# A change to a kernel

A Trainium2 kernel in raw Bass. Each change is traced through the code before it is run; then its result is given, and at the end why.

## The inputs

From the reference program:

~~~python
D_MODEL = 1024
BATCH = 1
SEQ = 512
DEPTH = 1
DEC_BATCH = 8
DEC_SEQ = 4
PAST_LEN = 256
PAGE_SIZE = 128
HEAD_DIM = 64
H_A = 6
H_B = 6
C_GROUPS = 4
C_GROUP_DIM = 64
W_A = H_A * HEAD_DIM
W_B = H_B * HEAD_DIM
W_C = C_GROUPS * C_GROUP_DIM
MIX_WIDTH = W_A + W_B + W_C
IN_WIDTH = 3 * W_A + 3 * W_B + 2 * W_C
MOBA_BLOCK = 256
MOBA_TOPK = 3
MOBA_QBLOCK = 64
SB_QBLOCK = 128
CHUNK = 128
D_FF = 4 * D_MODEL
DEEPNORM_ALPHA = (2 * DEPTH) ** 0.25
DEEPNORM_BETA = (8 * DEPTH) ** -0.25
LN_EPS = 1e-5
kernel_name = 'hymba_moba_stickbreak_gmlp_deepnorm_step'
_drawn_inputs = setup_inputs
def setup_inputs(seed: int = 0) -> dict:
    key = jax.random.key(seed)
    ks = jax.random.split(key, 24)
    n_pages = PAST_LEN // PAGE_SIZE
    n_used = DEC_BATCH * n_pages
    n_pool = n_used + n_used // 4
    f32 = jnp.float32
    nrm = lambda k, shape, s: jax.random.normal(k, shape, f32) * s
    cshape = (DEPTH, n_pool, PAGE_SIZE, H_A, HEAD_DIM)
    cshape_b = (DEPTH, n_pool, PAGE_SIZE, H_B, HEAD_DIM)
    page_table = jax.random.permutation(ks[6], n_pool)[:n_used].astype(jnp.int32).reshape(DEC_BATCH, n_pages)
    w_in = nrm(ks[7], (DEPTH, D_MODEL, IN_WIDTH), D_MODEL ** -0.5)
    col = jnp.arange(IN_WIDTH)
    is_value = ((col >= 2 * W_A) & (col < 3 * W_A)) | ((col >= 3 * W_A + 2 * W_B) & (col < 3 * W_A + 3 * W_B))
    w_in = w_in * jnp.where(is_value, DEEPNORM_BETA, 1.0).astype(f32)
    return {
        'x_prompt': nrm(ks[0], (BATCH, SEQ, D_MODEL), 1.0),
        'x_sample': nrm(ks[1], (DEC_BATCH, DEC_SEQ, D_MODEL), 1.0),
        'cache_k_a': nrm(ks[2], cshape, 1.0),
        'cache_v_a': nrm(ks[3], cshape, 1.0),
        'cache_k_b': nrm(ks[4], cshape_b, 1.0),
        'cache_v_b': nrm(ks[5], cshape_b, 1.0),
        'page_table': page_table,
        'ln_in_g': 1.0 + nrm(ks[8], (D_MODEL,), 0.02),
        'ln_in_b': nrm(ks[9], (D_MODEL,), 0.02),
        'w_in': w_in,
        'w_out': nrm(ks[10], (DEPTH, MIX_WIDTH, D_MODEL), MIX_WIDTH ** -0.5 * DEEPNORM_BETA),
        'w_spatial': nrm(ks[11], (DEPTH, C_GROUPS, CHUNK, CHUNK), CHUNK ** -0.5),
        'b_spatial': 1.0 + nrm(ks[12], (DEPTH, C_GROUPS, CHUNK), 0.1),
        'ln_c_g': 1.0 + nrm(ks[13], (DEPTH, C_GROUPS, C_GROUP_DIM), 0.02),
        'ln_c_b': nrm(ks[14], (DEPTH, C_GROUPS, C_GROUP_DIM), 0.02),
        'ln1_g': 1.0 + nrm(ks[15], (DEPTH, D_MODEL), 0.02),
        'ln1_b': nrm(ks[16], (DEPTH, D_MODEL), 0.02),
        'w_ff1': nrm(ks[17], (DEPTH, D_MODEL, D_FF), D_MODEL ** -0.5 * DEEPNORM_BETA),
        'w_ff2': nrm(ks[18], (DEPTH, D_FF, D_MODEL), D_FF ** -0.5 * DEEPNORM_BETA),
        'ln2_g': 1.0 + nrm(ks[19], (DEPTH, D_MODEL), 0.02),
        'ln2_b': nrm(ks[20], (DEPTH, D_MODEL), 0.02),
    }
def setup_inputs(seed=0):
    import zlib
    import numpy as np
    out = dict(_drawn_inputs(seed))
    spreads = {}
    factors = {'b_spatial': 2.86,
     'ln_c_b': 2.917,
     'ln1_g': 7.824,
     'ln1_b': 7.8,
     'ln2_g': 8.055,
     'ln2_b': 8.361}
    for name, (base, spread) in spreads.items():
        noise = np.random.default_rng([zlib.crc32(name.encode()), seed]).standard_normal(out[name].shape)
        drawn = base * np.exp(spread * noise) if base else spread * noise
        out[name] = __import__('jax').numpy.asarray(drawn.astype(out[name].dtype))
    for name, factor in factors.items():
        out[name] = (out[name] * factor).astype(out[name].dtype)
    return out
~~~

## The kernel

This version passes the check below. Parts that the changes do not touch are left out, as marked.

~~~python
from contextlib import ExitStack
import numpy as np
from concourse import mybir
ALU = mybir.AluOpType
ACT = mybir.ActivationFunctionType
AX_X = mybir.AxisListType.X
F32 = mybir.dt.float32
F32R = mybir.dt.float32r
I32 = mybir.dt.int32
P = 128
D_MODEL = 1024
KT = D_MODEL // P
SEQ = 512
NB = 8
NQ = 4
NS = NB * NQ
T = SEQ + NS
QT = SEQ // P
CUT = NS + 2 * P
WIDE = (T - CUT, CUT)
SAMPLES, PROMPT = slice(0, NS), slice(NS, T)
HD = 64
H = 6
PAIRS = H // 2
W_ATT = H * HD
GROUPS = 4
W_C = GROUPS * HD
PAST = 256
PAGE = 128
PAGES = PAST // PAGE
# ... lines 31 to 37 left out
assert max(SEQ, PAST + NQ) <= 2 * MOBA_BLOCK and MOBA_TOPK >= 2
SLOPES = [0.25, 0.0625, 0.015625, 0.00390625, 0.5, 0.125]
NEG = -1e30
SK = PAST + NS
IN_UNITS = 22
OUT_UNITS = D_MODEL // P
FG = 4
NG = D_FF // (P * FG)
FF_UNITS = 2 * NG * FG
UNITS = IN_UNITS + OUT_UNITS + FF_UNITS
# ... lines 48 to 54 stand in the diff
Y_ORDER = (0, 1, QT, 2, 3)
def tile_cols(t):
    return SAMPLES if t == QT else slice(NS + P * t, NS + P * (t + 1))
def _pack(*sizes):
    at, out = 0, {}
    for name, cols in sizes:
        out[name] = (at, cols)
        at += cols
    return out, at
# ... lines 64 to 69 stand in the diff
                 k_a_sample, v_a_sample, k_b_sample, v_b_sample, v_c_sample):
    n_pool = cache_k_a.shape[0]
    key_pages = (cache_k_a, cache_k_b)
    value_pages = [c.rearrange("l n p h d -> (l n) p (h d)") for c in (cache_v_a, cache_v_b)]
    x_rows = [x_prompt[0, t * P:(t + 1) * P, :] for t in range(QT)]
# ... lines 75 to 80 left out
    with ExitStack() as ctx:
        def sb(name, shape, dt=F32, to=None):
            return (to or ctx).enter_context(nc.sbuf_tensor(name, shape, dt))
        def sem(name):
            return ctx.enter_context(nc.semaphore(name))
        cst = sb("cst", [P, CONSTS])
        h_hi = sb("h_hi", [P, KT, T], F32R)
        h_lo = sb("h_lo", [P, KT, T], F32R)
        m_hi = sb("m_hi", [P, KT, T], F32R)
        m_lo = sb("m_lo", [P, KT, T], F32R)
        w_raw = sb("w_raw", [P, STAGE, KT * P])
        w_hi = sb("w_hi", [P, RING, KT * P], F32R)
        w_lo = sb("w_lo", [P, RING, KT * P], F32R)
        lnp = sb("lnp", [P, 4, KT])
        eps = sb("eps", [P, 1])
        warm = sb("warm", [P, 1])
        qbd = [sb(f"qbd{y}", [P, NB, PAIRS, 32]) for y in range(2)]
        dist_r = sb("dist_r", [P, SEQ], F32R)
        sid_r = sb("sid_r", [P, H, P], F32R)
# ... lines 100 to 108 stand in the diff
        ph = ExitStack()
        xin = sb("xin", [P, QT + 1, D_MODEL], to=ph)
        x_n = sb("x_n", [P, KT, T], to=ph)
        dist = sb("dist", [P, SEQ], to=ph)
# ... lines 113 to 116 left out
        x_sh = sb("x_sh", [P, QT + 1], to=ph)
        ph.close()
        after_x = ExitStack()
        z_c = sb("z_c", [P, 4, T], to=after_x)
# ... lines 121 to 141 stand in the diff
        vsq = sb("vsq", [P, QT + 1, W_C], to=sa)
        v_s = sb("v_s", [P, 4, (QT + 1) * GROUPS], to=sa)
        lnc = sb("lnc", [P, 2, W_C], to=sa)
# ... lines 145 to 158 stand in the diff
        mean_b = sb("mean_b", [P, T], to=ff)
        sd_b = sb("sd_b", [P, T], to=ff)
        rstd_b = sb("rstd_b", [P, T], to=ff)
        sq = sb("sq", [P, KT, CUT], to=ff)
        r_sum = sb("r_sum", [P, T], to=ff)
        sq_sum = sb("sq_sum", [P, T], to=ff)
        relu = sb("relu", [P, FG, T], to=ff)
        hid = sb("hid", [P, 2, T], to=ff)
        wo = ExitStack()
        wo_hi = sb("wo_hi", [P, OUT_UNITS - RING, KT * P], F32R, to=wo)
        wo_lo = sb("wo_lo", [P, OUT_UNITS - RING, KT * P], F32R, to=wo)
# ... lines 170 to 178 left out
        acc = ctx.enter_context(nc.psum_tensor("acc", [P, 4, 512], F32))
        s_bank = [ctx.enter_context(nc.psum_tensor(f"s_bank{j}", [P, 512], F32)) for j in range(2)]
        t_bank = ctx.enter_context(nc.psum_tensor("t_bank", [P, 512], F32))
        o_bank = ctx.enter_context(nc.psum_tensor("o_bank", [P, 512], F32))
# ... lines 183 to 188 stand in the diff
        x_loaded = [sem(f"x_loaded{j}") for j in range(QT + 1)]
        const_loaded, const2_loaded, s_const_loaded = sem("const_loaded"), sem("const2_loaded"), sem("s_const_loaded")
        pages_loaded = sem("pages_loaded")
        x_stat = sem("x_stat")
# ... lines 193 to 202 left out
        hi_done, lo_done = sem("hi_done"), sem("lo_done")
# ... lines 204 to 211 left out
        kv_out = [sem(f"kv_out{j}") for j in range(2)]
        s_ready = sem("s_ready")
        row_maxed, max_ready = sem("row_maxed"), sem("max_ready")
        p_written = sem("p_written")
        rsum_inverted = sem("rsum_inverted")
        stick_left = sem("stick_left")
        p_scaled = sem("p_scaled")
        pt_ready, pt_read = sem("pt_ready"), sem("pt_read")
        o_ready = sem("o_ready")
        mhi_ready, m_ready = sem("mhi_ready"), sem("m_ready")
        gelu_done = sem("gelu_done")
        vt_ready, vt_read = sem("vt_ready"), sem("vt_read")
        vt_zero, wbd_zero = sem("vt_zero"), sem("wbd_zero")
        v_steps, v_sq = sem("v_steps"), sem("v_sq")
        g_loaded, wsp_ready = sem("g_loaded"), sem("wsp_ready")
        mix_ready = sem("mix_ready")
# ... lines 228 to 234 stand in the diff
        s_stick_left = sem("s_stick_left")
        s_scaled = sem("s_scaled")
        s_probs_turned, s_probs_copied = sem("s_probs_turned"), sem("s_probs_copied")
        s_values_done = sem("s_values_done")
# ... lines 239 to 264 left out
        def xt_banks(k):
            a, b = ((acc[:, 2, :], acc[:, 3, :]), (t_bank[:, :], o_bank[:, :]))[k % 2]
            return a[:, 0:SEQ], b[:, 0:NS]
        def out_bank(q):
            return acc[:, (q + 2) % 4, 0:WIDE[OUT_ORDER[q][0]]]
        def item(n):
            i, s = divmod(n, 8)
            return i, s, s // 2, s % 2, P * (s // 2 + 1)
        OWN = (slice(0, HD), slice(HD, P))
        Q_PARTS = (slice(0, 2 * P), slice(2 * P, SEQ))
# ... lines 275 to 278 left out
        def y_banks(o):
            return ((s_bank[0][:, :], s_bank[1][:, :]), (t_bank[:, :], o_bank[:, :]),
                    (acc[:, 2, :], acc[:, 3, :]))[o % 3]
        def last_bank(q):
            return acc[:, q % (4 if q < KT else 2), 0:WIDE[1 - q // KT]]
        TURNS = [(0, 0), (0, 1), (1, 0), (1, 1), (2, 0), (2, 1), (3, 0), (4, 0), (3, 1), (4, 1)]
# ... lines 285 to 291 stand in the diff
        MLP_HEAD = [("up", 0), ("up", 1), ("down", 0)]
        MLP_BODY = [("up", 2), ("down", 1), ("up", 3), ("down", 2)]
        MLP_ROUNDS = (NG - 2) // 2
        MLP_TAIL = [("last", NG - 1)]
        UPS, DOWNS = FG, KT
        FF0 = IN_UNITS + OUT_UNITS
        def act_reads(n):
            return min(n, IN_UNITS)
        def dve_reads(n):
            return min(n, IN_UNITS) + 2 * max(0, n - IN_UNITS)
        OUT_ORDER = [(0, m) for m in range(RING)] + [(1, 0)] + [(0, m) for m in range(RING, KT)] \
# ... lines 303 to 320 left out
        def _(sp):
            at, n = CONST["ident"]
            for t in X_ORDER[:2]:
                sp.dma_start(x_rows_sb(t), x_rows[t]).then_inc(x_loaded[t], 16)
            sp.dma_start(cst[:, at:at + n], consts[:, at:at + n]).then_inc(const_loaded, 16)
            sp.dma_start(lnp[:, :, :], ln_cols).then_inc(const_loaded, 16)
            for t in X_ORDER[2:]:
                sp.dma_start(x_rows_sb(t), x_rows[t]).then_inc(x_loaded[t], 16)
            def load_unit(u, slot, count):
                if count is not None:
                    sp.wait_ge(lo_done, count)
                sp.dma_start(w_raw[:, slot, :], weights[u]).then_inc(w_loaded[slot], 16)
            def load_first(u):
                load_unit(u, u % STAGE, u - STAGE + 1 if u >= STAGE else None)
            def load_keys(n):
# ... lines 336 to 342 stand in the diff
            sp.dma_start(dist[:, :], consts[:, CONSTS:CONSTS + SEQ]).then_inc(const2_loaded, 16)
# ... lines 344 to 350 stand in the diff
            for n in range(2):
                load_keys(n)
            for u in range(8, IN_UNITS + 1):
                load_first(u)
            sp.wait_ge(p_written, 8 * (2 * PAIRS - 1))
            sp.wait_ge(kv_turned, 3 * (2 * PAIRS - 1))
            sp.wait_ge(z_copied, 2 * PAIRS - 1)
            for n in range(2, 4):
# ... lines 359 to 387 stand in the diff
                for j in range(FG):
                    load_unit(c["unit"] + j, (FF0 + j) % STAGE, c["unit"] + (j - STAGE + 1))
            mlp(sp, segment)
            for j, row in enumerate((ln2_g, ln2_b)):
                sp.dma_start(ln2[:, j, :], row.to_broadcast([P, D_MODEL])).then_inc(ln2_loaded, 16)
            def store(o, j, done, count):
                t = Y_ORDER[o]
                dst = y_prompt[0, P * t:P * (t + 1), :] if t < QT else y_sample.rearrange("b t d -> (b t) d")
                sp.wait_ge(done, count)
                sp.dma_start(dst[:, 512 * j:512 * (j + 1)],
# ... lines 398 to 405 left out
            sp.wait_ge(y_written, 16 * 2 * (QT + 1))
            for j in range(2):
                sp.wait_ge(kv_out[j], 16 * 6)
            sp.wait_ge(samples_written, 16 * 5)
        @block.gpsimd
        def _(pool):
            def lo_part(slot, stage, u):
                pool.wait_ge(hi_done, u + 1)
                pool.tensor_tensor(w_lo[:, slot, :], w_raw[:, stage, :],
                                   w_hi[:, slot, :].bitcast(F32), ALU.subtract).then_inc(lo_done, 1)
# ... lines 416 to 433 left out
            def keep_samples(i):
                y, p = divmod(i, PAIRS)
# ... lines 436 to 439 left out
                for h in range(2):
                    r = slice(HD * h, HD * (h + 1))
                    pool.tensor_copy(qbd[y][r, :, p, 8 * p + NQ * h:8 * p + NQ * (h + 1)],
                                     z_q[i % 2][r, SAMPLES].rearrange("d (b q) -> d b q", q=NQ)).then_inc(q_copied, 1)
                    pool.wait_ge(q_copied, 2 * i + h + 1)
                pool.tensor_copy(k_new[y][:, p, :], z_kv[i % 2][:, 0, SAMPLES]).then_inc(z_copied, 1)
# ... lines 446 to 452 stand in the diff
                if u >= 7 and (u - 7) % 3 == 0 and (u - 7) // 3 < 6:
                    pool.wait_ge(lo_done, u + 1)
                    keep_samples((u - 7) // 3)
            pool.wait_ge(m_ready, 6)
            pool.wait_ge(kv_out[0], 16 * 6)
            pool.wait_ge(kv_out[1], 16 * 6)
# ... lines 459 to 461 left out
            for g in range(GROUPS):
                j, g2 = divmod(g, 2)
# ... lines 464 to 466 left out
            for b in range(NB):
                pool.dma_start(wbd[NQ * b:NQ * (b + 1), :, NQ * b:NQ * (b + 1)],
                               w_spatial[0:NQ, :, 0:NQ]).then_inc(g_loaded, 16)
            pool.wait_ge(g_loaded, 16 * (3 + GROUPS + NB))
# ... lines 471 to 473 left out
            for u in range(IN_UNITS + RING, FF0):
                pool.wait_ge(hi_done, u + 1)
                pool.tensor_tensor(wo_lo[:, u - IN_UNITS - RING, :], w_raw[:, u % STAGE, :],
                                   wo_hi[:, u - IN_UNITS - RING, :].bitcast(F32), ALU.subtract).then_inc(lo_done, 1)
            for u in range(FF0, FF0 + RING):
                lo_part(u % RING, u % STAGE, u)
# ... lines 480 to 488 left out
            def segment(kind, par, prev, c):
# ... lines 490 to 492 left out
                for j in range(FG):
                    lo_part((FF0 + j) % RING, (FF0 + j) % STAGE, c["unit"] + j)
# ... lines 495 to 505 left out
        def _(act):
            def hi_part(slot, stage, u, used, loaded):
                if used is not None:
                    act.wait_ge(half_done, used)
                act.wait_ge(w_loaded[stage], loaded)
                act.activation(w_hi[:, slot, :], w_raw[:, stage, :], ACT.Copy).then_inc(hi_done, 1)
            def hi_unit(u):
                hi_part(u % RING, u % STAGE, u, 2 * (u - RING + 1) if u >= RING else None, 16 * (u // STAGE + 1))
            act.wait_ge(zeroed, 1)
            act.activation(warm[:, :], eps[:, :], ACT.Sqrt)
            for o in range(QT + 2):
# ... lines 517 to 524 left out
                elif o:
# ... lines 526 to 531 left out
            for k in range(1, KT, 2):
                act.wait_ge(xt_ready, k + 1)
                for dst, src in zip((PROMPT, SAMPLES), xt_banks(k)):
                    act.activation(x_n[:, k, dst], src, ACT.Identity, bias=lnp[:, 1, k:k + 1],
# ... lines 536 to 542 left out
            def read_half(u):
                i, j = divmod(u, 3)
                act.wait_ge(half_done, 2 * u + 1)
                src = acc[:, 0, 0:WIDE[0]]
                if u >= 18:
                    act.activation(z_c[:, C_TILE[u - 18], halves(0)], src, ACT.Copy).then_inc(acc_act, 1)
# ... lines 549 to 554 left out
                if j == 0:
                    act.activation(z_q[i % 2][:, halves(0)], src, ACT.Copy, scale=SCALE).then_inc(acc_act, 1)
                else:
                    act.activation(z_kv[i % 2][:, j - 1, halves(0)], src, ACT.Copy).then_inc(acc_act, 1)
            def stack_q_hi(i, part):
# ... lines 560 to 562 left out
                if i:
                    act.wait_ge(s_ready, 8 * (i - 1) + 4 * (part + 1))
                for h in range(2):
                    src = z_q[i % 2][OWN[h], NS + cols.start:NS + cols.stop]
                    for order in range(2):
                        act.activation(q_st[OWN[h ^ order], h, order, cols], src, ACT.Copy).then_inc(q_stack_hi, 1)
            def stack_k_hi(i):
                act.wait_ge(acc_act, 3 * i + 2)
                act.wait_ge(acc_dve, 3 * i + 2)
                for h in range(2):
                    act.activation(k_st(i)[OWN[h], h, :], z_kv[i % 2][OWN[h], 0, PROMPT], ACT.Copy).then_inc(k_stack_hi, 1)
            for u in range(3):
                read_half(u)
                hi_unit(u + RING)
# ... lines 577 to 579 left out
                elif u == 1:
                    stack_k_hi(0)
            def probs(n):
                i, s, t, h, L = item(n)
                b = n % 2
                if i < PAIRS:
                    act.wait_ge(max_ready, n + 1)
                else:
                    act.wait_ge(s_ready, n + 1)
                    act.wait_ge(p_scaled, n - 1)
                    act.activation(keep[:, b, 0:L], s_bank[b][:, 0:L], ACT.Sigmoid, scale=-1.0)
                if n >= 3:
                    act.wait_ge(pt_ready, n - 2)
                if i < PAIRS:
                    act.activation(prob[:, n % 3, 0:L], s_bank[b][:, 0:L], ACT.Exp, bias=nmx[:, b:b + 1],
                                   accum_out=rsum[:, b:b + 1]).then_inc(p_written, 1)
                else:
                    act.activation(prob[:, n % 3, 0:L], s_bank[b][:, 0:L], ACT.Sigmoid).then_inc(p_written, 1)
# ... lines 598 to 602 left out
            for n in range(ITEMS + 4):
                i, s = divmod(n, 8)
                if n < ITEMS:
                    probs(n)
                if n < ITEMS and s < 2:
                    act.wait_ge(kv_turned, 3 * i + s + 1)
                    if i >= 2:
                        act.wait_ge(kv_out[i % 2], 32 * (i // 2))
                    y, p = divmod(i, PAIRS)
                    dst = (k_tok, v_tok)[s][i % 2]
                    act.activation(dst[:, :, :], acc[:, 3, :], ACT.Copy).then_inc(kv_act, 1)
                    act.wait_ge(kv_act, 2 * i + s + 1)
                    act.dma_start(kv_prompt[y][s][:, :, P * p:P * (p + 1)], dst[:, :, :]).then_inc(kv_out[i % 2], 16)
                if 2 <= n < ITEMS + 2:
# ... lines 617 to 620 left out
                if n == ITEMS + 1:
# ... lines 622 to 624 left out
                if n < ITEMS:
# ... lines 626 to 629 left out
                    if s in (2, 5, 7):
                        u = 3 * (i + 1) + (2, 5, 7).index(s)
                        hi_unit(u + RING)
                    if i + 1 < 2 * PAIRS and s == 4:
# ... lines 634 to 638 left out
            def s_softmax(g):
# ... lines 640 to 645 left out
                else:
                    act.wait_ge(s_scores_done, g + 1)
                    act.wait_ge(s_scaled, g)
                    act.activation(s_keep[:, :], t_bank[:, 0:SK], ACT.Sigmoid, scale=-1.0)
                    act.activation(s_prob[:, :], t_bank[:, 0:SK], ACT.Sigmoid).then_inc(s_probs_written, 1)
            act.wait_ge(m_ready, 6)
# ... lines 652 to 657 left out
            act.wait_ge(acc_act, IN_UNITS)
            act.wait_ge(acc_dve, IN_UNITS)
# ... lines 660 to 665 left out
            for gi in range(1, 5):
                g = gi - 1
                y, grp = divmod(g, 2)
                act.wait_ge(s_probs_turned, g + 1)
                act.activation(s_pt[:, 0:2, :], o_bank[:, 0:2 * P], ACT.Copy).then_inc(s_probs_copied, 1)
                act.activation(s_pt[0:NS, 2, :], o_bank[0:NS, 2 * P:3 * P], ACT.Copy).then_inc(s_probs_copied, 1)
# ... lines 672 to 685 left out
                act.activation(m_hi[:, 3 * y:3 * y + 3, 16 * grp:16 * (grp + 1)],
                               s_bank[1][:, 0:48].rearrange("p (t c) -> p t c", c=16), ACT.Copy).then_inc(s_hi_done, 1)
# ... lines 688 to 693 left out
            for u in range(IN_UNITS + RING, FF0):
                act.wait_ge(w_loaded[u % STAGE], 16 * (u // STAGE + 1))
                act.activation(wo_hi[:, u - IN_UNITS - RING, :], w_raw[:, u % STAGE, :], ACT.Copy).then_inc(hi_done, 1)
# ... lines 697 to 702 left out
            def mean_copy(hf):
                act.wait_ge(mean_ready, hf + 1)
                act.activation(mean_b[:, halves(hf)], s_bank[hf][:, 0:WIDE[hf]], ACT.Copy).then_inc(mean_copied, 1)
# ... lines 706 to 767 left out
        def _(dve):
# ... lines 769 to 806 left out
            def read_half(u):
                i, j = divmod(u, 3)
                dve.wait_ge(half_done, 2 * u + 2)
                src = acc[:, 1, 0:WIDE[1]]
                if u >= 18:
                    dve.tensor_copy(z_c[:, C_TILE[u - 18], halves(1)], src).then_inc(acc_dve, 1)
# ... lines 813 to 818 left out
                if j == 0:
                    dve.tensor_scalar(z_q[i % 2][:, halves(1)], src, SCALE, None, ALU.mult).then_inc(acc_dve, 1)
                else:
                    dve.tensor_copy(z_kv[i % 2][:, j - 1, halves(1)], src).then_inc(acc_dve, 1)
# ... lines 823 to 842 left out
            def row_max(n):
                i, s, t, h, L = item(n)
                b = n % 2
                dve.wait_ge(s_ready, n + 1)
                dve.tensor_reduce(mx[:, b:b + 1], s_bank[b][:, 0:L], AX_X, ALU.max).then_inc(row_maxed, 1)
                dve.wait_ge(row_maxed, n + 1)
                dve.tensor_scalar(nmx[:, b:b + 1], mx[:, b:b + 1], -1.0, None, ALU.mult).then_inc(max_ready, 1)
            def normalise(n):
                i, s, t, h, L = item(n)
                b = n % 2
                dve.wait_ge(p_written, n + 1)
                dve.reciprocal(rinv[:, b:b + 1], rsum[:, b:b + 1]).then_inc(rsum_inverted, 1)
                dve.wait_ge(rsum_inverted, n + 1)
                dve.tensor_scalar(prob[:, n % 3, 0:L], prob[:, n % 3, 0:L], rinv[:, b:b + 1], None,
                                  ALU.mult).then_inc(p_scaled, 1)
            def stick(n):
                i, s, t, h, L = item(n)
                b = n % 2
                dve.wait_ge(p_written, n + 1)
# ... lines 862 to 864 left out
                dve.wait_ge(stick_left, n - 8 * PAIRS + 1)
                dve.tensor_tensor(prob[:, n % 3, 0:L - 1], prob[:, n % 3, 0:L - 1], left[:, b, 1:L],
                                  ALU.mult).then_inc(p_scaled, 1)
            dve.wait_ge(const2_loaded, 32)
            for n in range(ITEMS + 4):
# ... lines 870 to 881 left out
                if i >= 1 and s == 3:
                    dve.wait_ge(mhi_ready, i)
                    dve.tensor_tensor(m_lo[:, i - 1, PROMPT], o_bank[:, :], m_hi[:, i - 1, PROMPT].bitcast(F32),
                                      ALU.subtract).then_inc(m_ready, 1)
# ... lines 886 to 894 left out
            dve.wait_ge(kv_out[0], 16 * 6)
            dve.wait_ge(kv_out[1], 16 * 6)
# ... lines 897 to 900 left out
            def s_max(g):
                dve.wait_ge(s_scores_done, g + 1)
                at = 4 * g
                dve.tensor_reduce(s_stats[:, at:at + 1], t_bank[:, 0:SK], AX_X, ALU.max).then_inc(s_maxed, 1)
# ... lines 905 to 934 left out
            def mix(j, cols, src, at, parts, width):
# ... lines 936 to 939 left out
                dve.tensor_tensor(tj, src.rearrange("p (c t) -> p c t", t=width), row, ALU.add).then_inc(mix_steps, 1)
                dve.wait_ge(mix_steps, done + 1)
                dve.tensor_tensor(z_c[:, j, cols], z_c[:, j, cols], tmp[:, at:at + n], ALU.mult).then_inc(mix_steps, 1)
            def mix_rest(count, cols):
                dve.wait_ge(mix_hi, count)
                dve.tensor_tensor(m_lo[:, 6:8, cols], z_c[:, 0:2, cols], m_hi[:, 6:8, cols].bitcast(F32),
                                  ALU.subtract).then_inc(mix_lo, 1)
            for gi in range(1, 5):
                g = gi - 1
                y, grp = divmod(g, 2)
# ... lines 950 to 956 left out
                dve.wait_ge(s_values_done, g + 1)
# ... lines 958 to 965 left out
                if gi == 1:
                    dve.wait_ge(g_loaded, 16 * (3 + GROUPS + NB))
# ... lines 968 to 1007 left out
            for q, (hf, m) in enumerate(OUT_ORDER):
# ... lines 1009 to 1012 left out
                dve.wait_ge(half_done, 2 * IN_UNITS + q + 1)
                dve.scalar_tensor_tensor(res[:, m, halves(hf)], res[:, m, halves(hf)], ALPHA,
                                         out_bank(q), ALU.mult, ALU.add).then_inc(acc_dve, 1)
                dve.wait_ge(acc_dve, IN_UNITS + q + 1)
# ... lines 1017 to 1078 left out
            def segment(kind, par, prev, c):
# ... lines 1080 to 1097 left out
                elif kind == "up":
                    for j in range(UPS):
# ... lines 1100 to 1105 left out
                        up_tile(j, par, slice(0, T), hid_squared, done, hid_hi_done, done).then_inc(hid_lo_done, 1)
# ... lines 1107 to 1154 left out
        def _(pe):
# ... lines 1156 to 1174 left out
            def product(wh, wl, slot, cols, hi, lo, ks, out, hf, part=slice(None)):
                work = [(k, pas) for k in range(len(ks)) for pas in range(3)]
                for k, pas in work[part]:
# ... lines 1178 to 1180 left out
                    mm = pe.matmul(out, w[:, slot, cols(k)], x[:, ks[k], halves(hf)],
# ... lines 1182 to 1186 left out
            def in_unit(u, c):
                if c == 0:
                    pe.wait_ge(lo_done, u + 1)
# ... lines 1190 to 1194 left out
                product(w_hi, w_lo, u % RING, cols, h_hi, h_lo, range(KT), acc[:, hf, 0:WIDE[hf]], hf,
# ... lines 1196 to 1206 left out
            def scores(n):
                i, s, t, h, L = item(n)
                b = n % 2
                if n >= 2:
                    pe.wait_ge(p_written, n - 1)
# ... lines 1212 to 1217 left out
                out = s_bank[b]
                q = q_st[:, h, :, P * t:P * (t + 1)]
                k = k_st(i)[:, h, 0:L]
                if i < PAIRS:
                    pe.matmul(out[:, 0:L], sid_r[:, 2 * i + h, :], dist_r[:, SEQ - L:SEQ], start=True, stop=False)
                    pe.matmul(out[:, 0:L], q[:, 0, :], k, start=False, stop=False)
                    pe.matmul(out[:, 0:L], q[:, 1, :], k, start=False, stop=True).then_inc(s_ready, 1)
                else:
                    pe.matmul(out[:, 0:L], q[:, 0, :], k, start=True, stop=False)
                    pe.matmul(out[:, 0:L], q[:, 1, :], k, start=False, stop=False)
                    pe.matmul(out[:, L - P:L], id_r[:, :], below_r[:, :], start=False, stop=True).then_inc(s_ready, 1)
            def turn_probs(n):
                i, s, t, h, L = item(n)
                pe.wait_ge(p_scaled, n + 1)
# ... lines 1232 to 1236 left out
            def values(n):
                i, s, t, h, L = item(n)
                pe.wait_ge(pt_read, n + 1)
                if t == 0:
                    pe.wait_ge(kv_act, 2 * i + 2)
                    if i:
                        pe.wait_ge(m_ready, i)
                for kb in range(t + 1):
                    for hh in range(2):
                        r = slice(HD * hh, HD * (hh + 1))
                        mm = pe.matmul(o_bank[r, P * t:P * (t + 1)], v_tok[i % 2][:, kb, r],
                                       prob_t[hh][:, t * (t + 1) // 2 + kb, :], start=(kb == 0), stop=(kb == t))
                mm.then_inc(o_ready, 1)
            def turn_kv(i, s):
                src = z_kv[i % 2]
# ... lines 1252 to 1258 left out
                if s < 2:
                    for t in range(QT):
                        mm = pe.transpose(acc[:, 3, P * t:P * (t + 1)], src[:, s, tile_cols(t)], ident(P))
                else:
                    for w in range(2):
                        mm = pe.transpose(acc[0:NS, 3, P * w:P * (w + 1)], src[:, w, SAMPLES], ident(P))
                mm.then_inc(kv_turned, 1)
            fill = [(u, c) for u in range(3, IN_UNITS) for c in range(8)]
            for n in range(ITEMS + 4):
                i, s = divmod(n, 8)
                if n < ITEMS:
# ... lines 1270 to 1275 left out
                if 2 <= n < ITEMS + 2:
# ... lines 1277 to 1281 left out
                if n < ITEMS and s < 3:
# ... lines 1283 to 1285 left out
            def out_half(q, ks=range(KT)):
                hf, m = OUT_ORDER[q]
                if ks[0] == 0:
                    pe.wait_ge(lo_done, IN_UNITS + m + 1)
                    if q >= 4:
                        pe.wait_ge(acc_dve, IN_UNITS + q - 3)
                wh, wl, slot = (w_hi, w_lo, (IN_UNITS + m) % RING) if m < RING else (wo_hi, wo_lo, m - RING)
                product(wh, wl, slot, cols, m_hi, m_lo, range(KT), out_bank(q), hf,
# ... lines 1294 to 1297 left out
            def mean_step(hf):
                over_partitions(hf, s_bank[hf], r_sum, r_sums, mean_ready)
            def var_step(hf):
                over_partitions(hf, (t_bank, o_bank)[hf], sq_sum, sq_sums, var_ready)
            pe.wait_ge(m_ready, 2 * PAIRS - 1)
            out_half(0, range(0, 3))
            pe.wait_ge(m_ready, 2 * PAIRS)
            pe.wait_ge(gelu_done, 1)
            pe.wait_ge(acc_act, IN_UNITS)
            pe.wait_ge(acc_dve, IN_UNITS)
            for t in range(QT):
                for ct in range(2):
                    mm = pe.transpose(acc[:, t // 2, W_C * (t % 2) + P * ct:W_C * (t % 2) + P * (ct + 1)],
                                      z_c[:, 2 + ct, tile_cols(t)], ident(P))
            mm.then_inc(vt_ready, 1)
# ... lines 1313 to 1319 stand in the diff
                if gi:
                    pe.wait_ge(s_probs_written, gi)
                pe.matmul(t_bank[:, 0:SK], id_r[:, :], sb_r[:, gi, :], start=True, stop=False)
                for new in range(2):
                    for p in range(PAIRS):
                        for b4 in range(4):
                            out = t_bank[32 * b4:32 * (b4 + 1), slice(PAST, SK) if new else slice(0, PAST)]
                            keys = k_new[y][:, p, :] if new else keys_of(4 * gi + b4)[:, :, p, :]
                            mm = pe.matmul(out, qbd[y][:, 4 * grp + b4, p, :], keys, start=False,
                                           stop=(new == 1 and p == PAIRS - 1), tile_position=(0, 32 * b4))
                mm.then_inc(s_scores_done, 1)
            def turn_s_probs(g):
# ... lines 1332 to 1338 left out
                pe.transpose(o_bank[0:NS, 2 * P:3 * P], s_prob[:, 2 * P:SK], ident(P)).then_inc(s_probs_turned, 1)
            def s_values(g):
                y = g // 2
                pe.wait_ge(s_probs_copied, 2 * (g + 1))
                if g:
                    pe.wait_ge(s_own_masked, g)
# ... lines 1345 to 1354 stand in the diff
                                           stop=True, tile_position=(0, 32 * b4))
                mm.then_inc(s_values_done, 1)
            def s_pick(g):
                pe.wait_ge(s_own_masked, g + 1)
# ... lines 1359 to 1362 left out
                for p in range(PAIRS):
                    mm = pe.matmul(s_bank[1][:, 16 * p:16 * (p + 1)], s_own[:, P * p:P * (p + 1)], c_("s_pick"),
# ... lines 1365 to 1376 left out
            def mix_samples():
                pe.wait_ge(s_lo_done, 3)
                for j in range(2):
                    for g2 in range(2):
                        g = 2 * j + g2
                        mm = pe.matmul(s_bank[1][HD * g2:HD * (g2 + 1), 64 + NS * j:64 + NS * (j + 1)],
# ... lines 1383 to 1420 left out
            def up_half(j, hf, part=slice(None)):
                product(w_hi, w_lo, (FF0 + j) % RING, cols, h_hi, h_lo, range(KT),
                        acc[:, 2 * (j % 2) + hf, 0:WIDE[hf]], hf, part)
            def down_half(j, mj, par, out, hf):
                product(w_hi, w_lo, (FF0 + j) % RING, lambda f: slice(2 * P * f + P * mj, 2 * P * f + P * (mj + 1)),
                        m_hi, m_lo, [FG * par + f for f in range(FG)], out, hf)
            def segment(kind, par, prev, c):
                first = (0, 2) if prev == "down" else (1, 1)
                if kind == "up" and prev is None:
                    for hf in range(2):
                        for j in range(UPS):
                            if hf == 0:
                                pe.wait_ge(lo_done, c["unit"] + j + 1)
# ... lines 1434 to 1444 left out
                            elif hf == 1 and j == 1:
                                pass
                            elif hf == 0 and j == 2:
# ... lines 1448 to 1452 left out
                elif kind == "up":
                    for j in range(UPS):
                        pe.wait_ge(lo_done, c["unit"] + (j + 1))
# ... lines 1456 to 1460 left out
                elif kind == "down":
                    pe.wait_ge(hid_lo_done, (c["down"] + 1) * FG)
                    for j in range(FG):
                        pe.wait_ge(lo_done, c["unit"] + (j + 1))
# ... lines 1465 to 1471 left out
                else:
                    pe.wait_ge(hid_lo_done, (c["down"] + 1) * FG)
                    for q in range(2 * DOWNS):
                        hf, m = 1 - q // DOWNS, q % DOWNS
                        if q < DOWNS and m % 2 == 0:
                            pe.wait_ge(lo_done, c["unit"] + m // 2 + 1)
# ... lines 1478 to 1507 left out
def constants():
    c = np.zeros((P, CONSTS + SEQ), np.float32)
    s = np.zeros((P, S_CONSTS), np.float32)
    def put(name, a):
        to, where = (c, CONST) if name in CONST else (s, S_CONST)
        at, n = where[name]
        to[:a.shape[0], at:at + n] = a
    i = np.arange(P)[:, None]
    put("ident", np.eye(P))
    j = np.arange(SEQ)[None, :] - (SEQ - P)
# ... lines 1518 to 1524 left out
    key = np.arange(SK)[None, :]
    new = key - PAST
    rel = new % NQ - q
    for grp in range(2):
        at = np.arange(grp * SK, (grp + 1) * SK)
        own = (new >= 0) & (new // NQ == 4 * grp + b)
        for name, a in (("s_bias", np.where(key < PAST, slope * (new - q), np.where(own & (rel <= 0), slope * rel, NEG))),
                        ("s_neg", np.where((key < PAST) | (own & (rel < 0)), 0.0, NEG))):
            s[:, S_CONST[name][0] + at] = a
    put("mean", np.full((P, P), 1.0 / D_MODEL))
    put("s_head", (np.arange(W_ATT)[None, :] // HD == h))
# ... lines 1536 to 1541 left out
    def columns(w, at, n=P):
# ... lines 1543 to 1598 left out
~~~

## The check

Each version is built for the chip and then run in the instruction-level simulator with its race detector on. The run must end, and the outputs must be finite and agree with the reference within bounds. A version can fail by a data race, a semaphore race, a deadlock, NaN or inf, wrong values, a read of memory that it has not written, or a refusal by the build. The simulator fills memory that was never written with NaN and refuses most reads of bytes that still belong to an earlier tile. The race detector takes semaphore waits and drains, with what follows from them, as order. Queue order serves between TensorE's matmuls and transposes, except in the row-tile case below; on another engine it does not order a compute instruction's write after an earlier compute instruction's read, whatever the distance. It also counts as data races, when nothing orders them, two engines on one PSUM bank and 32-partition quadrant, reads included; two matmuls from different row tiles of one tiling mode into one bank and quadrant; and two Pool instructions in which different Q7 cores both read or both write the same 16 partitions, the cores being counted from each operand's start partition. A wait on an engine's compute instruction covers its earlier compute instructions. Most reads of SBUF or PSUM bytes last written under another tensor's name are refused, padding included.

## Change 1, to the kernel above

~~~diff
--- before.py
+++ after.py
@@ -48,7 +48,10 @@
 STAGE = 2
 RING = 4
 ITEMS = 2 * PAIRS * QT * 2
-K_RING = 7
+K_RING = 8
+K_EARLY = 2
+K_SLOT = (*range(8), 2, 3, 4, 5, 6, 7, 2, 3)
+V_IN_KEYS = {(1, 2): 0, (1, 3): 1, (3, 0): 0, (3, 1): 1, (3, 2): 4, (3, 3): 5}
 DVE_CENTRES = 4
 X_ORDER = (QT, *range(QT))
 C_TILE = (2, 3, 0, 1)
@@ -64,6 +67,7 @@
 CONST, CONSTS = _pack(("ident", P), ("below_neg", P), ("upto", P), ("mean", P))
 S_CONST, S_CONSTS = _pack(("s_bias", 2 * SK), ("s_neg", 2 * SK), ("s_head", W_ATT),
                           ("s_pick", 16), ("s_chunk", NS))
+S_ROWS = 4 * SK
 def hybrid_layer(nc, x_prompt, x_sample, weights, cache_k_a, cache_v_a, cache_k_b, cache_v_b,
                  page_table, ln_cols, w_spatial, b_spatial, lnc_g, lnc_b, ln2_g, ln2_b, consts, s_consts,
                  y_prompt, y_sample, k_a_prompt, v_a_prompt, k_b_prompt, v_b_prompt,
@@ -100,9 +104,10 @@
         id_r = sb("id_r", [P, P], F32R)
         below_r = sb("below_r", [P, P], F32R)
         early = ExitStack()
-        s_cst = sb("s_cst", [P, S_CONSTS], to=early)
+        s_rows = sb("s_rows", [P, S_ROWS], to=early)
+        k_t0 = sb("k_t0", [P, K_EARLY, PAGES, PAIRS, PAGE], to=early)
+        s_cst = sb("s_cst", [P, S_CONSTS - S_ROWS], to=early)
         sb_r = sb("sb_r", [P, 4, SK], F32R, to=early)
-        k_t0 = sb("k_t0", [P, 2, PAGES, PAIRS, PAGE], to=early)
         ptab = sb("ptab", [1, NB * PAGES], I32, to=early)
         early.close()
         res = sb("res", [P, KT, T])
@@ -121,21 +126,24 @@
         k_new = [sb(f"k_new{y}", [P, PAIRS, NS], to=after_x) for y in range(2)]
         kv_new = [sb(f"kv_new{y}", [NS, 2, W_ATT], to=after_x) for y in range(2)]
         pr = ExitStack()
-        k_tok = [sb(f"k_tok{j}", [P, QT, P], to=pr) for j in range(2)]
-        v_tok = [sb(f"v_tok{j}", [P, QT, P], to=pr) for j in range(2)]
-        z_q1 = sb("z_q1", [P, T], to=pr)
-        keep = sb("keep", [P, 2, SEQ], to=pr)
-        left = sb("left", [P, 2, SEQ], to=pr)
+        k_tok1 = sb("k_tok1", [P, QT, P], to=pr)
+        v_tok1 = sb("v_tok1", [P, QT, P], to=pr)
         prob = sb("prob", [P, 3, SEQ], to=pr)
         prob_t = [sb(f"prob_t{h}", [P, QT * (QT + 1) // 2, P], to=pr) for h in range(2)]
         mx = sb("mx", [P, 2], to=pr)
         nmx = sb("nmx", [P, 2], to=pr)
         rsum = sb("rsum", [P, 2], to=pr)
         rinv = sb("rinv", [P, 2], to=pr)
+        k_tok0 = sb("k_tok0", [P, QT, P], to=pr)
+        v_tok0 = sb("v_tok0", [P, QT, P], to=pr)
+        keep = sb("keep", [P, 2, SEQ], to=pr)
+        left = sb("left", [P, 2, SEQ], to=pr)
+        z_kv0 = sb("z_kv0", [P, 2, T], to=pr)
         z_q0 = sb("z_q0", [P, T], to=pr)
-        z_q = [z_q0, z_q1]
-        z_kv = [sb(f"z_kv{j}", [P, 2, T], to=pr) for j in range(2)]
+        z_q1 = sb("z_q1", [P, T], to=pr)
+        z_kv1 = sb("z_kv1", [P, 2, T], to=pr)
         q_st = sb("q_st", [P, 2, 2, SEQ], F32R, to=pr)
+        k_tok, v_tok, z_q, z_kv = (k_tok0, k_tok1), (v_tok0, v_tok1), (z_q0, z_q1), (z_kv0, z_kv1)
         pr.close()
         sa = ExitStack()
         vt = sb("vt", [P, QT + 1, W_C], to=sa)
@@ -145,14 +153,16 @@
         wsp = sb("wsp", [P, GROUPS, CHUNK], to=sa)
         wbd = sb("wbd", [NS, GROUPS, NS], to=sa)
         bsp = sb("bsp", [P, 2, CHUNK], to=sa)
-        v_pg = sb("v_pg", [P, 4, PAGES, W_ATT], to=sa)
         s_keep = sb("s_keep", [P, SK], to=sa)
         s_left = sb("s_left", [P, SK], to=sa)
         s_prob = sb("s_prob", [P, SK], to=sa)
         s_pt = sb("s_pt", [P, 3, P], to=sa)
         s_own = sb("s_own", [P, W_ATT], to=sa)
         s_stats = sb("s_stats", [P, 8], to=sa)
-        k_t = sb("k_t", [P, K_RING - 2, PAGES, PAIRS, PAGE], to=sa)
+        after_left = sb("after_left", [P, 232], to=sa)
+        v_pg = sb("v_pg", [P, 3, PAGES, W_ATT], to=sa)
+        k_t = sb("k_t", [P, K_RING - K_EARLY, PAGES, PAIRS, PAGE], to=sa)
+        v_pg0 = sb("v_pg0", [P, PAGES, W_ATT], to=sa)
         sa.close()
         after_x.close()
         ff = ExitStack()
@@ -183,6 +193,10 @@
         def c_(name, r=P, lo=0, hi=None):
             where, t = (CONST, cst) if name in CONST else (S_CONST, s_cst)
             at, n = where[name]
+            if t is s_cst and at < S_ROWS:
+                t = s_rows
+            elif t is s_cst:
+                at -= S_ROWS
             return t[0:r, at + lo:at + (n if hi is None else hi)]
         def ident(r):
             return c_("ident", r, 0, r)
@@ -228,7 +242,7 @@
         mix_steps = sem("mix_steps")
         mix_hi, mix_lo = sem("mix_hi"), sem("mix_lo")
         kp_loaded = [sem(f"kp_loaded{j}") for j in range(K_RING)]
-        vp_loaded = [sem(f"vp_loaded{j}") for j in range(4)]
+        vp_loaded = [sem(f"vp_loaded{j}") for j in range(8)]
         s_scores_done = sem("s_scores_done")
         s_maxed, s_max_negated = sem("s_maxed"), sem("s_max_negated")
         s_probs_written = sem("s_probs_written")
@@ -285,7 +299,18 @@
         def turned(o, j):
             return TURNS.index((o, j)) + 1
         def keys_of(n):
-            return k_t0[:, n % K_RING] if n % K_RING < 2 else k_t[:, n % K_RING - 2]
+            slot = K_SLOT[n]
+            return k_t0[:, slot] if slot < K_EARLY else k_t[:, slot - K_EARLY]
+        def keys_sem(n):
+            return kp_loaded[K_SLOT[n]], 16 * PAGES * (K_SLOT[:n].count(K_SLOT[n]) + 1)
+        def values_of(gi, b4, pg):
+            if (gi, b4) in V_IN_KEYS:
+                return keys_of(V_IN_KEYS[gi, b4])[:, pg].rearrange("p c k -> p (c k)")
+            if gi == 1:
+                return w_raw[:, b4, W_ATT * pg:W_ATT * (pg + 1)]
+            return v_pg[:, b4 - 1, pg, :] if b4 else v_pg0[:, pg, :]
+        def values_sem(gi, b4):
+            return vp_loaded[4 * (gi % 2) + b4], 16 * PAGES * (gi // 2 + 1)
         def halves(hf):
             return (slice(CUT, T), slice(0, CUT))[hf]
         block = ctx.enter_context(nc.Block())
@@ -336,7 +361,7 @@
                 y, b = divmod(n, NB)
                 for pg in range(PAGES):
                     sp.dma_start(keys_of(n)[:, pg],
-                                 key_pages[y][pages[PAGES * b + pg]]).then_inc(kp_loaded[n % K_RING], 16)
+                                 key_pages[y][pages[PAGES * b + pg]]).then_inc(keys_sem(n)[0], 16)
             for u in range(STAGE):
                 load_first(u)
             sp.dma_start(cst[:, at + n:CONSTS], consts[:, at + n:CONSTS]).then_inc(const2_loaded, 16)
@@ -344,7 +369,8 @@
             sp.dma_start(ptab[:, :], page_table.rearrange("(a b) p -> a (b p)", a=1)).then_inc(pages_loaded, 16)
             for u in range(STAGE, 8):
                 load_first(u)
-            sp.dma_start(s_cst[:, :], s_consts).then_inc(s_const_loaded, 16)
+            sp.dma_start(s_cst[:, :], s_consts[:, S_ROWS:]).then_inc(s_const_loaded, 16)
+            sp.dma_start(s_rows[:, :], s_consts[:, 0:S_ROWS]).then_inc(s_const_loaded, 16)
             sp.wait_ge(pages_loaded, 16)
             pages = [sp.value_load(ptab[0:1, n:n + 1], min_val=0, max_val=n_pool - 1)
                      for n in range(NB * PAGES)]
@@ -359,29 +385,43 @@
                 load_keys(n)
             for u in range(IN_UNITS + 1, IN_UNITS + RING):
                 load_first(u)
-            sp.wait_ge(p_written, ITEMS)
+            def load_values(gi, b4):
+                for pg in range(PAGES):
+                    y, grp = divmod(gi, 2)
+                    sp.dma_start(values_of(gi, b4, pg),
+                                 value_pages[y][pages[PAGES * (4 * grp + b4) + pg]]).then_inc(values_sem(gi, b4)[0], 16)
+            sp.wait_ge(s_ready, ITEMS)
             sp.wait_ge(kv_turned, 3 * 2 * PAIRS)
             sp.wait_ge(z_copied, 2 * PAIRS)
             for n in range(4, K_RING):
                 load_keys(n)
-            sp.wait_ge(m_ready, 6)
+            load_values(0, 0)
+            sp.wait_ge(p_scaled, ITEMS)
             sp.wait_ge(kv_out[0], 16 * 6)
-            sp.wait_ge(kv_out[1], 16 * 6)
-            loaded = K_RING
-            for gi in range(4):
-                y, grp = divmod(gi, 2)
-                if gi:
-                    sp.wait_ge(s_values_done, gi)
-                for b4 in range(4):
-                    for pg in range(PAGES):
-                        src = value_pages[y][pages[PAGES * (4 * grp + b4) + pg]]
-                        sp.dma_start(v_pg[:, b4, pg, :], src).then_inc(vp_loaded[b4], 16)
-                ahead = min(2 * NB, 4 * gi + 12)
-                for n in range(loaded, ahead):
-                    if n >= K_RING:
-                        sp.wait_ge(s_scores_done, (n - K_RING) // 4 + 1)
-                    load_keys(n)
-                loaded = max(loaded, ahead)
+            for b4 in range(1, 4):
+                load_values(0, b4)
+            sp.wait_ge(lo_done, IN_UNITS + RING)
+            load_values(1, 0)
+            load_values(1, 1)
+            sp.wait_ge(s_scores_done, 1)
+            load_values(1, 2)
+            load_values(1, 3)
+            for n in (8, 9):
+                load_keys(n)
+            sp.wait_ge(s_scores_done, 2)
+            for n in (10, 11, 12, 13):
+                load_keys(n)
+            sp.wait_ge(s_values_done, 1)
+            for b4 in range(4):
+                load_values(2, b4)
+            sp.wait_ge(s_scores_done, 3)
+            for n in (14, 15):
+                load_keys(n)
+            load_values(3, 2)
+            load_values(3, 3)
+            sp.wait_ge(s_values_done, 2)
+            load_values(3, 0)
+            load_values(3, 1)
             for u in range(IN_UNITS + RING, FF0):
                 load_first(u)
             def segment(kind, par, prev, c):
@@ -446,7 +486,7 @@
             for u in range(4, IN_UNITS + RING):
                 lo_part(u % RING, u % STAGE, u)
                 if u in (10, 12):
-                    pool.wait_ge(s_const_loaded, 16)
+                    pool.wait_ge(s_const_loaded, 32)
                     a = 2 * ((u - 10) // 2)
                     src = c_("s_bias" if a == 0 else "s_neg")
                     pool.tensor_copy(sb_r[:, a:a + 2, :], src.rearrange("p (g k) -> p g k", k=SK)).then_inc(sb_ready, 1)
@@ -1313,7 +1353,7 @@
             def s_scores(gi):
                 y, grp = divmod(gi, 2)
                 for n in range(4 * gi, 4 * gi + 4):
-                    pe.wait_ge(kp_loaded[n % K_RING], 16 * PAGES * (n // K_RING + 1))
+                    pe.wait_ge(*keys_sem(n))
                 if gi == 0:
                     pe.wait_ge(sb_ready, 2)
                     pe.wait_ge(z_copied, 2 * PAIRS)
@@ -1345,10 +1385,10 @@
                 for pg in range(PAGES + 1):
                     for b4 in range(4):
                         if pg == 0:
-                            pe.wait_ge(vp_loaded[b4], 16 * PAGES * (g + 1))
+                            pe.wait_ge(*values_sem(g, b4))
                         r = slice(32 * b4, 32 * (b4 + 1))
                         if pg < PAGES:
-                            pe.matmul(s_bank[0][r, 0:W_ATT], s_pt[:, pg, r], v_pg[:, b4, pg, :], start=(pg == 0),
+                            pe.matmul(s_bank[0][r, 0:W_ATT], s_pt[:, pg, r], values_of(g, b4, pg), start=(pg == 0),
                                       stop=False, tile_position=(0, 32 * b4))
                         else:
                             mm = pe.matmul(s_bank[0][r, 0:W_ATT], s_pt[0:NS, 2, r], kv_new[y][:, 1, :], start=False,
~~~

### Trace

1. Hunks in order.
 - Constants: `K_RING = 8`, `K_EARLY`, `K_SLOT`, `V_IN_KEYS`; `S_ROWS = 4*288 = 1152`.
 - Early block: `s_rows`, `k_t0`, `s_cst` (now 432 columns), `sb_r`, `ptab`.
 - `pr` and `sa` reordered; `v_pg` is moved and now has 3 slots; `after_left` and `v_pg0` are new.
 - `c_` picks `s_rows` or a shifted `s_cst`.
 - `vp_loaded` grows from 4 to 8.
 - `keys_of`, `keys_sem`, `values_of`, `values_sem`.
 - SP: key semaphore, two constant loads, new page-load schedule.
 - Pool: `s_const_loaded` wait becomes 32.
 - PE: waits and value operands go through the helpers.

2. Constants. `s_bias` starts at 0 and `s_neg` at 576, both below 1152, so they are read from `s_rows`. `s_head` starts at 1152 and becomes column 0 of `s_cst`; `s_pick` becomes 384 and `s_chunk` 400, ending at 432. Two DMAs make 32 and Pool waits for 32. Each name is filled by its own DMA, so this closes. No other wait on this semaphore is printed.

3. Early block in bytes: `s_rows` 0–4608, `k_t0` 4608–10752, `s_cst` 10752–12480, `sb_r` 12480–17088. `res` (17408 bytes) covers all four. Can `res` be written while `k_t0` holds values (3,0) and (3,1)? The old `s_cst` lay wholly under `res` too, and its `s_head` and `s_pick` columns serve steps after `s_values(3)`. The first writer of `res` is left out, so nothing printed shows a fault.

4. `pr`, with 32-byte padding of the four `[P, 2]` tensors: `k_tok1` 0, `v_tok1` 2048, `prob` 4096, `prob_t` 10240–20480, `k_tok0` 20608, `v_tok0` 22656, `keep` 24704, `left` 28800–32896, `z_kv0` to 37248, `z_q0` to 39424, `z_q1` to 41600, `z_kv1` to 45952, `q_st` to 54144. `sa`: `s_pt` 19648–21184, `s_own` to 22720, `s_stats` to 22752, `after_left` to 23680, `v_pg` to 32896, `k_t` to 51328, `v_pg0` to 54400. The growth over the old maximum is 256 bytes, which is small.

5. Do the key loads overwrite live data? Keys 2 and 3 take 32896–39040, over `z_kv0` and `z_q0`. `p_written` 40, `kv_turned` 15 and `z_copied` 5 cover pair 4, the last even pair. Keys 4 to 7 take 39040–51328. `s_ready` 48 ends the reads of `q_st` and, through the stack waits, the stacks' reads of `z_q1`; `z_copied` 6 ends Pool's read of `z_q1`, and `kv_turned` 18 and `z_copied` 6 end the reads of `z_kv1`. `v_pg0` needs the same `q_st` condition. Closed.

6. `v_pg` covers the tail of `v_tok0`, then `keep` and `left`. `p_scaled` 48 ends the last `stick`, and `kv_out[0]` 96 ends the stores. PE's `values` of pair 4 precede its last `scores`, and the `s_ready` wait covers earlier PE work. `s_pt` and `s_own` now lie on `k_tok0`. DVE waits for both `kv_out` semaphores before `s_max`, and the first softmax and `s_pt` follow `s_max`. Closed by that chain.

7. Values in `w_raw`: (1,0) and (1,1) use columns 0–384 and 384–768 of stages 0 and 1. `sp.wait_ge(lo_done, IN_UNITS + RING)` is 26, reached by Pool's loop ending at unit 25, before its later waits. Unit 26 is loaded only after `s_values_done` 2. No cycle and no overwrite.

8. Key slots: n = 8, 9 reuse slots 2, 3 after scores 1; n = 10 to 13 reuse 4 to 7 after scores 2; n = 14, 15 reuse 2, 3 after scores 3. Slot 2 waits are 32, 64, 96, and every refill follows the score group containing the preceding wait. Closed.

9. Value destinations: (1,2), (1,3) take slots 0, 1 after scores 1. (3,2), (3,3) take slots 4, 5, last held by n = 10, 11, after scores 3. (3,0), (3,1) wait for values 2 before replacing (1,2), (1,3). The `(c k)` view is 3*128 = 384 columns, matching the page row. No data is overwritten early.

10. Value semaphores. Group 0 waits for 32 on `vp_loaded[0..3]` and group 2 for 64; the group 2 loads follow `s_values_done` 1, so these close. Group 1 waits for 32 on `vp_loaded[4..7]` and group 3 for 64. Loads (3,0), (3,1) follow `s_values_done` 2, so indices 4 and 5 close.

11. Indices 6 and 7: can a group 3 increment meet group 1's wait? `load_values(3, 2)` follows only `sp.wait_ge(s_scores_done, 3)`, which is `s_scores(2)`. Group 1's wait on `vp_loaded[6]` >= 32 is inside `s_values(1)`. SP never waits for (1,2) itself to land; its `s_values_done` 1 covers only group 0. The PE driver loop is left out. Printed signs put `s_scores(gi)` before `s_values(gi-1)`: the `gi`, `g = gi - 1` loops on ACT and DVE, and SP's separate wait for `s_values_done` 2 after scores 3, which would be redundant in the other order.

12. With that order, (1,2)'s two page DMAs add 16 each, and (3,2)'s two may be in flight as well. One page of (1,2) plus one of (3,2) gives 32 and releases PE. The Trainium skill's DMA page warns that DMAs sharing a semaphore can satisfy a wait with the later one's completions, and that one issuing queue gives no completion order. The old schedule gated each reload of a `vp_loaded` entry on `s_values_done`; this pair lost that gate. Index 7 has the same gap through (3,3).

13. Progress under the inferred order: scores 2 needs keys 8 to 11, loaded after scores 2 counts at most; values 1 needs its four loads, all issued by scores 1; scores 3 needs 14, 15, issued after scores 3 counts as group 2. No cycle appears.

14. Forecast: layout, key refills and value destinations hold. The fault met first is `vp_loaded[6]` (and `[7]`), where group 1's wait for 32 can be met by group 3's increments. It rests on the inferred PE order of scores before values.

Verdict before the run: it fails with a semaphore race (chance of passing: 20 in 100).

### Result

The version passed the check. It also gave the right result on a Trainium2 chip.

## Why change 1 passed

A near version failed with a data race:

~~~text
RaceCondition: Single-core race (core 0)
WRITE(left) without proper synchronization with prior op WRITE(k_t) that updates kp_loaded2 to 16, but this WRITE only waited on kp_loaded2 >= 0. The prior op is SDMA packets on HWDGE queue of SP (qSPDynamicHW) engines 0,1,2,3,4,5,6,7,8,9,10,11,12,13,14,15 (#39 on engine 0).
Prior Instruction I-280 :  SP DMACopy out=[dt.float32@k_t_set:[[4608, 128], [1, 384]], R64[SP_bcreg0_lo:SP_bcreg0_hi]] in=[dt.float32@cache_k_a_set:R[SP_tmp_278][[384, 128], [1, 384]], R64[SP_bcreg0_lo:SP_bcreg0_hi]] queue=qSPDynamicHW mode=Copy oob_is_err=True cce_op=AluOpType.bypass single_packet=False ant_dge_precooked=True  update:S[kp_loaded2]+=16
[cut]
~~~

From that version to this one:

~~~diff
--- before.py
+++ after.py
@@ -160,5 +160,5 @@
         s_own = sb("s_own", [P, W_ATT], to=sa)
         s_stats = sb("s_stats", [P, 8], to=sa)
-        after_left = sb("after_left", [P, 208], to=sa)
+        after_left = sb("after_left", [P, 232], to=sa)
         v_pg = sb("v_pg", [P, 3, PAGES, W_ATT], to=sa)
         k_t = sb("k_t", [P, K_RING - K_EARLY, PAGES, PAIRS, PAGE], to=sa)
~~~

The tightest place is the start of `k_t`. Keys 2 and 3 have ring slots 2 and 3, which `keys_of` maps to `k_t[:, 0]` and `k_t[:, 1]`, and are loaded after `sp.wait_ge(p_written, 8 * (2 * PAIRS - 1))`, which is 40. The last pair's items, 40 to 47, still write `left` in `stick`, and nothing makes those writes wait for the keys.

Only addresses keep them apart. In bytes from the start of `pr` and `sa`, with the small tensors padded to 32, `left` holds 28800 to 32896. `after_left` with 232 columns ends at 23680, and `v_pg` (9216 bytes) ends at 32896. So `k_t` begins exactly where `left` ends. Keys 2 and 3 then cover 32896 to 39040, memory of `z_kv0` and `z_q0`, which the waits before the load do release.

With 208 columns everything after `after_left` sits 96 bytes lower. `k_t` begins at 32800, on the last 24 columns of `left[:, 1]`. The message names that pair: `WRITE(left)` against the `k_t` load by I-280 that takes `kp_loaded2` to 16, key 2's first page. The rule, from the check and the message, is that a DMA's write and a compute instruction's write to shared bytes need a wait or a drain, or what follows from them, between them. `v_pg` may cover `left`, since its loads wait for `p_scaled` 48.

The trace in hindsight. The forecast was wrong. Steps 11 and 12 assumed that `s_scores_done` 3 says nothing about (1,2) and (1,3). Even in the assumed PE order it does.

SP issues those values before keys 8 and 9. `s_scores(2)` runs `pe.wait_ge(*keys_sem(n))` for both keys, at 64, before its increment. Every one of these transfers has 128 partitions outermost, so the Trainium skill's DMA page gives k = 16. That page also says an engine's semaphore increment lands only after all its earlier writes. Full counts on the keys therefore put the earlier values and their increments behind them on all 16 engines, before SP issues (3,2). The page's example of the missing FIFO order, which step 12 cited, is a later k = 1 transfer after a k = 16 one, which is not the case here. The passing version does not have this fault.

Step 13 is right that there is no cycle, but it writes group indices and counts alike: `s_scores(2)` needs keys 10 and 11, issued once `s_scores_done` is 2, and `s_scores(3)` needs 14 and 15, issued at 3.

Steps 4 and 5 had the right addresses but never noted the zero gap between `left` and `k_t`.

To carry over. When overlaid tensors are repacked, compare each early load's first byte with the end of every buffer still in use, padding tensors included. Before calling a shared DMA semaphore racy, follow the waits on later transfers of the same queue and check that all of them use all 16 engines.
